# A change to a kernel

A Trainium2 kernel in raw Bass. Each change is traced through the code before it is run; then its result is given, and at the end why.

## The inputs

From the reference program:

~~~python
D_MODEL = 1024
BATCH = 1
SEQ = 256
DEPTH = 1
N_HEADS = 8
HEAD_DIM = 64
ATTN_WIDTH = N_HEADS * HEAD_DIM
MOBA_BLOCK = 256
MOBA_TOPK = 3
MOBA_Q_CHUNK = 64
POOL_WINDOWS = (2, 4, 8, 16)
POOL_GROUPS = len(POOL_WINDOWS)
POOL_WIDTH = D_MODEL // 2
POOL_GROUP_WIDTH = POOL_WIDTH // POOL_GROUPS
N_BRANCHES = 2
IN_WIDTH = 3 * ATTN_WIDTH + POOL_WIDTH + N_BRANCHES * D_MODEL
REL_BUCKETS = 32
REL_MAX_DIST = 128
N_EXPERT_GROUPS = 4
EXPERTS_PER_GROUP = 8
N_EXPERTS = N_EXPERT_GROUPS * EXPERTS_PER_GROUP
EXPERT_TOPK = 2
D_EXPERT = D_MODEL // 2
N_MOD = 6
EPS = 1e-6
NEG_INF = -1e30
DEPTH_2 = 2
HGRN_WIDTH = D_MODEL // 4
HGRN_HEADS = HGRN_WIDTH // HEAD_DIM
HGRN_CHUNK = 64
FOURIER_WIDTH = D_MODEL // 4
FOURIER_GROUPS = FOURIER_WIDTH // HEAD_DIM
ATTN_WIDTH_2 = D_MODEL // 2
ATTN_HEADS = ATTN_WIDTH_2 // HEAD_DIM
MIX_WIDTH = HGRN_WIDTH + FOURIER_WIDTH + ATTN_WIDTH_2
DILATED_PATTERNS = ((128, 1), (512, 4), (2048, 16))
ROPE_THETA = 10000.0
D_FF = 4 * D_MODEL
def setup_inputs(seed=0):
    out = dict(first_inputs(seed))
    for name, value in second_inputs(seed + 1).items():
        if name != "x":
            out[name + "_2"] = value
    return out
def setup_inputs(seed=0):
    import zlib
    import numpy as np
    out = dict(_drawn_inputs(seed))
    spreads = {}
    factors = {'norm1_g': 3.507,
     'b_gate': 8.0,
     'rel_bias': 2.692,
     'b_router_group': 8.0,
     'b_router_expert': 6.841,
     'attn_norm_w_2': 3.903,
     'hgrn_lower_bounds_2': 4.699,
     'final_norm_w_2': 2.698}
    for name, (base, spread) in spreads.items():
        noise = np.random.default_rng([zlib.crc32(name.encode()), seed]).standard_normal(out[name].shape)
        drawn = base * np.exp(spread * noise) if base else spread * noise
        out[name] = jnp.asarray(drawn.astype(out[name].dtype))
    for name, factor in factors.items():
        out[name] = (out[name] * factor).astype(out[name].dtype)
    return out
~~~

## The kernel

This version passes the check below. Parts that the changes do not touch are left out, as marked.

~~~python
import concourse.bass as bass
import concourse.mybir as mybir
import numpy as np
from concourse.alu_op_type import AluOpType as ALU
F32 = mybir.dt.float32
I32 = mybir.dt.int32
ACT = mybir.ActivationFunctionType
AX = mybir.AxisListType
P = 128
D = 1024
S = 256
KC = D // P
# ... lines 13 to 88 left out
    m[:, 1, NM - 1] = (r // BLOCK == t // BLOCK) & (r >= t)
    put("hmask", m)
    a = np.zeros((4, S, S))
    for g, w in enumerate(WINDOWS):
        for t in pos:
            lo = max(t + 1 - w, 0)
            a[g, lo:t + 1, t] = 1.0 / (t + 1 - lo)
            a[g, t, t] -= 1.0
    put("pool_a", a.reshape(4, ST, P, S).transpose(2, 0, 1, 3))
    return c
def slot_constants():
    row = np.arange(P)
    tri = (row[:, None] < row[None]).astype(np.float32)
    slots = np.arange(1, SLOTS + 1, dtype=np.float32)
    return np.concatenate([tri, np.broadcast_to(slots, (P, SLOTS))], 1)
def bias_table():
    m = np.arange(NB_ROW)
    n = np.maximum(m - (P - 1), 0)
    nf = np.maximum(n, 1).astype(np.float32)
    big = 16 + (np.log(nf / np.float32(16)) / np.float32(np.log(8.0)) * np.float32(16)).astype(np.int32)
    b = np.where(n < 16, n, np.minimum(big, BUCKETS - 1))
    t = np.zeros((BUCKETS + 1, NB_ROW), np.float32)
    past = m >= P - 1
    t[b[past], m[past]] = 1.0
    t[BUCKETS, ~past] = NEG
    return t
T_EXP = T_ADA + T_IN + T_BRANCH + T_OUT
T_LAYERS = T_EXP + NE * T_EXPERT
# ... lines 117 to 123 stand in the diff
    for t in range(N_TILES):
        n = t % R if t < T_EXP else (t - T_EXP) % (R + RX) if t < T_LAYERS else (t - T_LAYERS) % RL
        slot.append(n)
        use.append(uses.get(n, 0))
        before.append(last.get(n, -1))
        uses[n], last[n] = use[-1] + 1, t
    return slot, use, before
SLOT, USE, BEFORE = slots()
SEMS = ("x_in prm_in prm_late ones_set cst_in late_in tab_in pos_in pool_in row_out bias_in mask_in slots_in result_out slots_freed ada_freed "
        "cact_ready cact_spread ada_rows ada_acc squares sq_added recip root h_scaled h_shifted trig_ready rope_ready lb_diff lb_exp lb_step "
        "dve_step shift_routed rms_ready route_exp_in route_exp_out picked most_known x_moe xw x_out "
        "row_max row_exp prob mixed1 "
        "mix_half o_half col_a col_b pick_ready pickw_ready gathered x_dve gy_act gy_dve "
        "silu_done act_ready act_turned a_copied put_turned put_ready last_scattered "
        "over_ready over_filled over_diag over_cb over_cbs over_gate over_up over_silu over_mul over_a over_done over_h "
        "sig_ready forget log_in log_f keys cum_ready "
        "ex_in ex_out decay pair_half_0 pair_half_1 far_out at_ready at_sum placed o_square o_scaled hg_ready q_turned k_turned rot_b rot_a rot_ready folded "
        "last_recip last_root h_last score_max score_exp prob_ready hid_ready relu_done first_product sum_ready sum_used diff_ready x_down two_added").split()
class Count:
    def __init__(self, sem):
        self.sem, self.n = sem, 0
    def up(self, ins):
        ins.then_inc(self.sem, 1)
        self.n += 1
        return ins
class Use:
    def __init__(self, n, use, ap):
        self.n, self.use, self.ap = n, use, ap
class G:
    def __init__(self, nc, ctx, dram, out):
        self.nc, self.dram, self.out = nc, dram, out
        sem = lambda n: ctx.enter_context(nc.semaphore(n))
        self.s = {n: sem(n) for n in SEMS}
        self.slot_filled = [sem(f"slot_filled_{i}") for i in range(R + RX)]
        self.bank_full = [sem(f"bank_full_{i}") for i in range(8)]
        self.bank_free = [sem(f"bank_free_{i}") for i in range(8)]
        self.step = Count(self.s["dve_step"])
# ... lines 161 to 164 left out
        self.owed = 0
# ... lines 166 to 197 left out
    def take(self, e, key, n=None):
# ... lines 199 to 201 left out
        u = self.at[key] = Use(n, self.fills[n], self.bank[n][:, :])
# ... lines 203 to 208 left out
    def full(self, e, *key):
        u = self.at[key]
        e.wait_ge(self.bank_full[u.n], u.use + 1)
        return u.ap
    def read(self, key, ins):
        return ins.then_inc(self.bank_free[self.at[key].n], 1)
    def evac(self, e, *key):
        u = self.at[key]
        e.wait_ge(self.bank_free[u.n], u.use + 1)
    def last(self, u, ins):
        return ins.then_inc(self.bank_full[u.n], 1)
    def filled(self, e, t):
        e.wait_ge(self.slot_filled[SLOT[t]], 16 * (USE[t] + 1))
        return self.ring[SLOT[t]]
    def hand_back(self, ins):
        if self.owed:
            ins.then_inc(self.s["slots_freed"], 1)
            self.owed -= 1
        return ins
    def after(self, e):
        if self.step.n:
            e.wait_ge(self.step.sem, self.step.n)
# ... lines 231 to 233 left out
        self.add, self.causal, self.out, self.pbuf, self.ptbuf = add, causal, out, pbuf, ptbuf
# ... lines 235 to 239 left out
def memory(g):
# ... lines 241 to 267 left out
    g.sq = g.gate[:, 0:KC * S].rearrange("p (k t) -> p k t", k=KC)
# ... lines 269 to 298 left out
    g.sq2 = g.chunks("sq2", 8)
    g.rs2, g.scr2 = g.area("rs2", S)[:, :], g.area("scr2", S)[:, :]
# ... lines 301 to 306 left out
    g.xw = g.m_all[:, 0:KC * S].rearrange("p (k t) -> p k t", k=KC)
# ... lines 308 to 311 left out
    near = g.sq2.rearrange("p h t -> p (h t)")
# ... lines 313 to 320 left out
    g.hid = g.chunks("hid", 32)
    g.sums = [g.ring[RL + n] for n in range(2)]
    g.cq_turned, g.ck_turned = (g.ring[RL][:, n * 4 * S:(n + 1) * 4 * S].rearrange("p (c t) -> p c t", c=4) for n in range(2))
    near_cols = g.sq2.rearrange("p h t -> p (h t)")
    apart = lambda a, n: a[:, n * 512:(n + 1) * 512].rearrange("p (k t) -> p k t", k=4)
    g.h_diff = [apart(near_cols, n) for n in range(3)]
    rest = [apart(a, n) for a in (g.ring[RL + 2], g.ring[RL + 3], g.m_all[:, KC * S:2 * KC * S]) for n in range(4)]
    g.hid_diff = [rest[3 * b:3 * b + 3] for b in range(4)]
    g.pair_a, g.pair_c = g.AL[:, 0:256], g.AL[:, 256:768]
    g.t1_last = apart(near_cols, 3)
# ... lines 331 to 353 left out
def layer_tile(l, j):
    return T_LAYERS + l * T_LAYER + j
# ... lines 356 to 363 left out
    if old in ADA_TILES:
        sp.wait_ge(g.s["ada_freed"], ADA_TILES.index(old) + 1)
    elif old < T_EXP:
        sp.wait_ge(g.s["slots_freed"], OTHER_TILES.index(old) + 1)
    elif T_EXP <= old < T_LAYERS:
        n = old - T_EXP
        sp.wait_ge(g.s["col_b" if n % 2 else "col_a"], n // 2 + 1)
    else:
        sp.wait_ge(g.s["slots_freed"], len(OTHER_TILES) + old - T_LAYERS + 1)
def sp_program(sp, g):
    w = g.dram["weights"]
    sp.dma_start(g.x_t[:, :], g.dram["x"]).then_inc(g.s["x_in"], 16)
    for t in range(T_LAYERS):
        slot_free(sp, g, t)
        sp.dma_start(g.ring[SLOT[t]][:, :], w[t]).then_inc(g.slot_filled[SLOT[t]], 16)
    sp.wait_ge(g.s["most_known"], 1)
    most = sp.value_load(g.most[0:1, 0:1])
    with sp.If(most > CAP):
        with sp.Fori(0, PAIRS) as i:
            for ex in range(2):
                sp.wait_ge(g.s["over_done"], i * 2 + (ex + 1))
                for n in range(T_EXPERT):
                    t = T_EXP + 4 * (n // 2) + 2 * (n % 2) + ex
                    sp.dma_start(g.ring[n][:, :], w[bass.ds(i * 12 + t, 1)].rearrange("a p f -> (a p) f")).then_inc(g.s["over_filled"], 16)
        sp.wait_ge(g.s["over_done"], NE + 1)
    for t in range(T_LAYERS, N_TILES):
        slot_free(sp, g, t)
# ... lines 391 to 400 stand in the diff
    for k in range(last + 1):
        ins = e.matmul(u.ap[:, 0:S], g.c("ones"), sq[:, k, :], start=k == 0, stop=k == last)
    g.last(u, ins)
def pe_norm_last(e, g):
    u = g.take(e, ("ss", 6))
    for k in (0, KC - 2, KC - 1):
        if k == 0:
            e.wait_ge(g.s["sq_added"], ADDED[6])
        else:
            e.wait_ge(g.s["squares"], SQUARES[6] + k + 1)
        ins = e.matmul(u.ap[:, 0:S], g.c("ones"), g.sq2[:, k, :], start=k == 0, stop=k == KC - 1)
    g.last(u, ins)
def pe_norm_two(e, g):
    u = g.take(e, ("ss", 2))
    for n, sq in enumerate((g.sq2, g.sq3)):
        e.wait_ge(g.s["two_added"], n + 1)
# ... lines 417 to 423 stand in the diff
        ready(k)
        ins = e.matmul(u.ap[:, 0:S], w[:, k * width + j * P:k * width + (j + 1) * P], acts[:, k, :], start=k == 0, stop=k == kc - 1)
        if k < kc - 1:
            g.hand_back(ins)
    g.last(u, ins)
def pe_tokens(e, g, key, w, acts, ready):
    for tt in range(ST):
        u = g.take(e, (*key, tt))
        for k in range(KC):
            ready(k)
            ins = e.matmul(u.ap[:, 0:256], acts[:, k, tt * P:(tt + 1) * P], w[:, k * 256:(k + 1) * 256], start=k == 0, stop=k == KC - 1)
            if k < KC - 1:
                g.hand_back(ins)
        g.last(u, ins)
def pe_scores(e, g, A, c):
    for qt in range(ST):
        for j in range(2):
            lo, nk = DH * j, A.keys(qt)
            u = g.take(e, (A.name, "s", c, j, qt))
            A.qk_ready(e, c)
            g.last(u, e.matmul(u.ap[:, 0:nk], A.q[lo:lo + DH, c, qt * P:(qt + 1) * P], A.k[lo:lo + DH, c, 0:nk], start=True, stop=True))
def pe_turn(e, g, A, c):
    for j in range(2):
        u = g.take(e, (A.name, "t", c, j))
        e.wait_ge(g.s["prob"], A.base + 4 * c + 2 * j + 2)
        for n, (kt, qt) in enumerate(A.pieces()):
            pr = A.pbuf[(4 * c + 2 * j + qt) % 8]
# ... lines 451 to 473 left out
def pe_ada_rows(e, g, i):
    w = g.filled(e, ada_tile(FRONT[i]))
# ... lines 476 to 496 left out
def pe_unread(e, g, n):
    e.wait_ge(g.s["ones_set"], 1)
    twice = g.c("ones").unsqueeze(1).to_broadcast([P, 2, P])
    for i in range(n):
        e.matmul(g.bank[5][:, 0:S].rearrange("p (n t) -> p n t", n=2), g.c("ones"), twice, start=True, stop=True)
def pe_first(e, g, A):
# ... lines 503 to 505 left out
    def part(j, ks):
        w = g.filled(e, in_tile(j))
        for jj in range(2):
            if ks[0] == 0:
                qk[j, jj] = g.take(e, ("qk", 2 * j + jj))
            u = qk[j, jj]
            for k in ks:
                h_ready(e, g, 0, k)
                ins = e.matmul(u.ap[:, 0:S], w[:, k * 256 + jj * P:k * 256 + (jj + 1) * P], g.h[:, k, :], start=k == 0, stop=k == KC - 1)
                if k < KC - 1 and (k, jj) != (ks[0], 0):
# ... lines 516 to 518 left out
        if ks[-1] == KC - 1:
            g.owed += 1
# ... lines 521 to 527 left out
    pe_norm_added(e, g, 0)
# ... lines 529 to 556 left out
    for j in range(4):
        w = g.filled(e, in_tile(4 + j))
        pe_tokens(e, g, ("vu", j), w, g.h, ready)
        g.owed += 1
# ... lines 561 to 565 left out
    for j in range(8):
        w = g.filled(e, in_tile(8 + j))
        for jj in range(2):
            pe_chunk(e, g, ("gate", 2 * j + jj), w, jj, 256, KC, g.h, ready)
        g.owed += 1
# ... lines 571 to 588 left out
    for j in range(2):
        w = g.filled(e, branch_tile(j))
        for jj in range(4):
            pe_chunk(e, g, ("attn", 4 * j + jj), w, jj, 512, 4, g.att, lambda k: g.evac(e, "a", "m", k))
        g.owed += 1
        if j:
            pe_ada_step(e, g, 20)
    for j in range(2):
        w = g.filled(e, branch_tile(2 + j))
        for jj in range(4):
            pe_chunk(e, g, ("pool", 4 * j + jj), w, jj, 512, 4, g.pol, lambda k: g.evac(e, "pol", k))
        g.owed += 1
        if not j:
            pe_ada_step(e, g, 21)
    for j in range(4):
        w = g.filled(e, branch_tile(4 + j))
        for jj in range(2):
            pe_chunk(e, g, ("out", 2 * j + jj), w, jj, 256, KC, g.h, lambda k: e.wait_ge(g.s["mixed1"], k + 1), (2 * j + jj) % 4)
        g.owed += 1
# ... lines 608 to 613 left out
def pe_logits(e, g, k):
    e.wait_ge(g.s["h_scaled"], KC + k + 1)
    for tt in range(ST):
        u = g.take(e, ("z", tt), 4 + tt) if k == 0 else g.at["z", tt]
        ins = e.matmul(u.ap[:, 0:36], g.xs[:, k, tt * P:(tt + 1) * P], g.p("w_router", k * 36, 36), start=k == 0, stop=k == KC - 1)
# ... lines 619 to 622 left out
def pe_turn_tokens(e, g, n, bank):
    u = g.take(e, ("h_tok", n), bank)
    for j in range(4):
        k, tt = 4 * (n % 2) + j, n // 2
        e.wait_ge(g.s["h_scaled"], KC + k + 1)
        ins = e.transpose(u.ap[:, j * P:(j + 1) * P], g.xs[:, k, tt * P:(tt + 1) * P], g.c("ident"))
    g.last(u, ins)
def pe_keep_busy(e, g, n):
    u = g.take(e, ("unread",), 6)
    e.wait_ge(g.s["h_scaled"], 2 * KC)
    for i in range(n):
        ins = e.matmul(u.ap[:, 0:512], g.xs[:, 0, 0:P], g.xs[:, 0:2, :], start=True, stop=True)
    g.last(u, ins)
def pe_route(e, g):
# ... lines 637 to 642 left out
    for tt in range(ST):
        ins = e.matmul(u.ap[:, tt:tt + 1], g.sq[:, 0, tt * P:(tt + 1) * P], g.c("ones", 0, 1), start=tt == 0, stop=True, skip_group_check=True)
# ... lines 645 to 666 left out
def pe_columns(e, g, tile, bank, blocks, stat, first, last):
    pair = [g.filled(e, tile + ex) for ex in range(2)]
# ... lines 669 to 676 left out
    for oc in range(KC):
        ins = e.matmul(g.bank[4 + oc // 2][:, (oc % 2) * S:(oc % 2 + 1) * S], gy[:, oc * P:(oc + 1) * P], put[:, :],
                       start=p == oc % 2 == 0, stop=False, skip_group_check=True)
        if p == PAIRS - 1 and oc % 2 == 1:
            ins.then_inc(g.s["last_scattered"], 1)
def pe_experts(e, g):
    s = g.s
    assert g.owed == 0
# ... lines 685 to 754 left out
        for oc in range(KC):
# ... lines 756 to 761 left out
def pe_layer(e, g, l):
# ... lines 763 to 765 left out
    raw = lambda which: lambda k: e.wait_ge(s["xw"], KC * (2 * l + which) + k + 1)
    def project(tile, oc):
        w = g.filled(e, layer_tile(l, tile))
        for jj in range(2):
            pe_chunk(e, g, ("in", l, oc + jj), w, jj, 256, KC, g.h, ready)
        g.owed += 1
    def tokens(tile, j):
        w = g.filled(e, layer_tile(l, tile))
        pe_tokens(e, g, ("av", l, j), w, g.h, ready)
        g.owed += 1
    for tile in range(2):
        w = g.filled(e, layer_tile(l, tile))
        for jj in range(2):
            pe_chunk(e, g, ("in", l, 4 + 2 * tile + jj), w, jj, 256, KC, g.xw, raw(0))
            if tile == jj == 0 and l:
                pe_norm_added(e, g, n)
            if tile == 0 and jj == 1 and l == 0:
                pe_norm_two(e, g)
        g.owed += 1
# ... lines 785 to 789 left out
    w = g.filled(e, layer_tile(l, 6))
    pe_chunk(e, g, ("in", l, 14), w, 0, 256, KC, g.h, ready)
    pe_hgrn(e, g, l, 0, 1)
    pe_chunk(e, g, ("in", l, 15), w, 1, 256, KC, g.h, ready)
    g.owed += 1
# ... lines 795 to 806 left out
        ins = e.matmul(u.ap[:, c * S:(c + 1) * S], g.c("headones"), g.tmp4[:, c, :], start=True, stop=True)
# ... lines 808 to 816 left out
        g.last(u, ins)
    g.cycle, g.turn = range(4), 0
    out = []
    pe_layer_scores(e, g, l, 1)
    pe_layer_turn(e, g, l, 0)
    pe_layer_scores(e, g, l, 2, (6, 7))
    pe_out_first(e, g, l, out)
    pe_layer_turn(e, g, l, 1)
    pe_layer_mix(e, g, l, 0)
    pe_layer_scores(e, g, l, 3)
    pe_out_first(e, g, l, out)
    pe_layer_turn(e, g, l, 2)
    pe_layer_mix(e, g, l, 1)
    pe_out_first(e, g, l, out)
    pe_layer_turn(e, g, l, 3)
    pe_layer_mix(e, g, l, 2)
    pe_out_first(e, g, l, out)
    pe_layer_mix(e, g, l, 3)
    g.cycle, g.turn = range(8), 0
    for j in range(4):
        w = g.filled(e, layer_tile(l, 12 + j))
        for jj in range(2):
            for k in range(4, KC):
                g.evac(e, "m", l, k - 4)
                ins = e.matmul(out[j].ap[:, jj * S:(jj + 1) * S], w[:, k * 256 + jj * P:k * 256 + (jj + 1) * P], g.mix[:, k, :],
                               start=False, stop=k == KC - 1, skip_group_check=True)
                if k < KC - 1:
# ... lines 844 to 861 stand in the diff
def quarters(w):
    v = w[:, :].rearrange("p (j k i c) -> p j k i c", j=2, k=4, i=2)
    return [[v[:, j, :, i, :] for j in range(2)] for i in range(2)]
def token_quarters(a):
    return [[a[:, 4 * j:4 * j + 4, t * P:(t + 1) * P] for t in range(2)] for j in range(2)]
def seven_block(l, i):
    if i < UPS:
        return ("up7", l, i), 0, 1
    mp = (i - UPS) // 4
# ... lines 871 to 880 stand in the diff
    if b == 0:
        for n in range(2):
            g.take(e, (*key, n))
    x, y = (g.at[(*key, n)] for n in range(2))
    e.wait_ge(g.s["diff_ready"], 5 * l + (1 if i < UPS else b + 2))
    def product(u, at, a, act, first):
        for k in range(4):
            ins = e.matmul(u.ap[:, at * P:(at + 1) * P], a[:, k, :], act[:, k, :], start=k == 0 and (of == 1 or (b == 0 and first)),
                           stop=k == 3 and b == of - 1, skip_group_check=of > 1)
            if k < 3:
                g.hand_back(ins)
        return ins
    product(x, 0, a11, b11, True)
    e.wait_ge(g.s["sum_ready"], SEVENS * l + i + 1)
    product(x, 2, s2, t2, False)
    product(y, 0, s1, t1, True)
    product(y, 1, s3, t3, False)
    product(y, 2, s4, b22, False).then_inc(g.s["sum_used"], 1)
    ins = product(x, 1, a12, b21, False)
    if b == of - 1:
        g.last(x, ins)
    ins = product(y, 3, a22, t4, False)
    if b == of - 1:
        g.last(y, ins)
    g.owed += 1
def pe_hgrn(e, g, l, dr, c):
    if c == 0:
        e.wait_ge(g.s["decay"], 16 * (2 * l + dr + 1))
        kt, qt = (0, 1) if dr == 0 else (1, 0)
# ... lines 910 to 1001 left out
def pe_out_first(e, g, l, out):
    j = len(out)
    w = g.filled(e, layer_tile(l, 12 + j))
    u = g.take(e, ("lout", l, j), 4 + j)
    for jj in range(2):
        for k in range(4):
# ... lines 1008 to 1011 left out
            e.matmul(u.ap[:, jj * S:(jj + 1) * S], w[:, k * 256 + jj * P:k * 256 + (jj + 1) * P], g.mix[:, k, :],
                     start=k == jj == 0, stop=False, skip_group_check=True)
# ... lines 1014 to 1028 left out
def act_norm(e, g, n, x, ready, sq, rs, scr):
    for k in range(KC):
        ready(k)
        e.activation(sq[:, k, :], x[:, k, :], ACT.Square).then_inc(g.s["squares"], 1)
    act_root(e, g, n, rs, scr)
def act_root(e, g, n, rs, scr):
    e.wait_ge(g.s["recip"], RECIPS[n])
    e.activation(rs, scr, ACT.Sqrt).then_inc(g.s["root"], 1)
# ... lines 1037 to 1050 left out
        ps = g.full(e, A.name, "m", c - 2)
# ... lines 1052 to 1054 left out
    ps = g.full(e, "rows", i)
# ... lines 1056 to 1059 left out
def act_first(e, g, A):
# ... lines 1061 to 1068 left out
    for j in range(4):
        e.activation(g.sq[:, 2 * j:2 * j + 2, :], g.x[:, 2 * j:2 * j + 2, :], ACT.Square).then_inc(s["squares"], 1)
    act_ada_rows(e, g, 0)
    act_ada_rows(e, g, 1)
    act_root(e, g, 0, g.rs, g.scr)
    for m in range(4):
# ... lines 1075 to 1078 left out
        for k in (2 * m, 2 * m + 1):
            e.wait_ge(s["h_scaled"], k + 1)
            e.activation(g.h[:, k, :], g.h[:, k, :], ACT.Identity, bias=g.mod[:, k:k + 1]).then_inc(s["h_shifted"], 1)
    e.dma_start(g.cst[:, P:early], g.dram["cst"][:, P:early]).then_inc(s["cst_in"], 16)
    e.dma_start(g.posi[:, :], g.dram["pos"].to_broadcast([P, S])).then_inc(s["pos_in"], 16)
    e.dma_start(g.tab[0:BUCKETS, :], g.dram["tab"][0:BUCKETS, :]).then_inc(s["tab_in"], 16)
    e.dma_start(g.tab_neg[0:HEADS, :], g.dram["tab"][BUCKETS:BUCKETS + 1, :].to_broadcast([HEADS, NB_ROW])).then_inc(s["tab_in"], 16)
# ... lines 1086 to 1089 left out
    for oc in range(8):
        ps = g.full(e, "qk", oc)
# ... lines 1092 to 1103 left out
        for oc in (2 * j, 2 * j + 1):
# ... lines 1105 to 1108 left out
        ps = g.full(e, "dif", gr)
        g.read(("dif", gr), e.copy(g.pbuf[gr], ps[:, 0:S]))
    for gr in range(4):
        ps = g.full(e, "pol", gr)
        g.read(("pol", gr), e.mul(g.pol[:, gr, :], ps[:, 0:S], g.p("pool_scale", gr, 1)))
    e.activation(g.small[:, 44:45], g.c("ones", 0, 1), ACT.Sqrt)
    for k in range(KC):
        g.evac(e, "out", k)
        e.activation(g.sq[:, k, :], g.x[:, k, :], ACT.Square).then_inc(s["squares"], 1)
    g.evac(e, "ss", 1)
    e.activation(g.rms, g.rms, ACT.Sqrt).then_inc(s["root"], 1)
# ... lines 1120 to 1150 left out
def act_layer(e, g, l):
    s = g.s
    if l == 0:
        for k in range(KC):
            e.wait_ge(s["x_moe"], k + 1)
            e.activation(g.sq2[:, k, :], g.x[:, k, :], ACT.Square).then_inc(s["squares"], 1)
            e.activation(g.sq3[:, k, :], g.x[:, k, :], ACT.Square, scale=g.p("gf", k, 1)).then_inc(s["squares"], 1)
        e.wait_ge(s["recip"], 3)
        e.activation(g.r1, g.inv1, ACT.Sqrt).then_inc(s["root"], 1)
        act_root(e, g, 2, g.rs2, g.scr2)
    else:
        act_norm(e, g, 4, g.x, lambda k: act_down(e, g, 0, k), g.sq2, g.rs2, g.scr2)
    def evict(oc):
        ps = g.full(e, "in", l, oc)[:, 0:S]
# ... lines 1165 to 1190 left out
    for oc in range(10, 14):
# ... lines 1192 to 1199 left out
    for oc in (2, 3):
# ... lines 1201 to 1212 left out
    for c in range(2):
        ps = g.full(e, "o", l, c)[:, 0:S]
        e.wait_ge(g.s["o_half"], 2 * l + c + 1)
        g.read(("o", l, c), e.copy(o[:, c, :], ps))
        g.evac(e, "o", l, c)
        e.activation(g.tmp4[:, c, :], o[:, c, :], ACT.Square).then_inc(s["o_square"], 1)
    for c in range(2):
        ps = g.full(e, "V", l, c)[:, 0:S]
        e.wait_ge(s["ex_in"], 32 * (l + 1))
        g.read(("V", l, c), e.copy(g.V[:, c, :], ps))
    act_layer_exp(e, g, l, 0)
    e.wait_ge(s["o_scaled"], 2 * l + 1)
    e.activation(inv, g.tmp4[:, 2:4, :], ACT.Sqrt).then_inc(s["root"], 1)
    tokens(2)
    for c in range(2):
        ps = g.full(e, "four", l, c)[:, 0:S]
        e.wait_ge(s["decay"], 32 * (l + 1))
        g.read(("four", l, c), e.copy(g.mix[:, 2 + c, :], ps))
    act_layer_exp(e, g, l, 1)
    act_layer_turn(e, g, l, 0)
    act_layer_exp(e, g, l, 2)
    act_layer_turn(e, g, l, 1)
    act_layer_mix(e, g, l, 0)
    act_layer_exp(e, g, l, 3)
    act_layer_turn(e, g, l, 2)
    act_layer_mix(e, g, l, 1)
    act_layer_turn(e, g, l, 3)
    act_layer_mix(e, g, l, 2)
# ... lines 1241 to 1250 stand in the diff
        e.wait_ge(s["relu_done"], UPS * l + i + 1)
        e.activation(two, two, ACT.Square).then_inc(s["hid_ready"], 1)
def act_first_product(e, g, key):
    x = g.full(e, *key, 0)
    e.copy(g.one_a, x[:, 0:P]).then_inc(g.s["first_product"], 1)
# ... lines 1256 to 1265 stand in the diff
        g.evac(e, "in", l, 10 + 4 * which + c)
    if l:
        e.wait_ge(g.s["sum_used"], SEVENS * l)
    for q in range(4):
        to = q ^ 1
        e.dma_start(dst[32 * to:32 * to + 32, :, :], src[32 * q:32 * q + 32, :, :]).then_inc(g.s["k_turned" if which else "q_turned"], 16)
def act_layer_exp(e, g, l, c):
    for h in (2 * c, 2 * c + 1):
        m, total = g.small[:, 4 * h:4 * h + 2], g.small[:, 4 * h + 2:4 * h + 4]
        e.wait_ge(g.s["score_max"], 8 * l + h + 1)
        for qt in range(ST):
            pr = g.prob[h % 4][:, qt * S:(qt + 1) * S]
            e.activation(pr, pr, ACT.Exp, bias=m[:, qt:qt + 1], accum_out=total[:, qt:qt + 1]).then_inc(g.s["score_exp"], 1)
def act_layer_turn(e, g, l, c):
    for h in (2 * c, 2 * c + 1):
        ps = g.full(e, "t", l, h)
        if h >= 4:
            g.full(e, "m", l, c - 2)
            e.wait_ge(g.s["mix_half"], 4 * (l + 1) + c - 1)
        g.read(("t", l, h), e.copy(g.prob_t[h % 4], ps))
def act_layer_mix(e, g, l, c):
    ps = g.full(e, "m", l, c)
    e.wait_ge(g.s["mix_half"], 4 * (l + 1) + c + 1)
    g.read(("m", l, c), e.copy(g.mix[:, 4 + c, :], ps[:, 0:S]))
def act_decay(e, g, l, dr, lv):
    u = NL * (2 * l + dr) + lv
    X = g.mix[:, 2 * (u % 2):2 * (u % 2) + 2, :]
# ... lines 1293 to 1298 left out
        ps = g.full(e, "far", l, dr, j)
        e.copy(g.AL[:, (4 * dr + 2 * j) * P:(4 * dr + 2 * j + 2) * P], ps[:, 0:2 * P]).then_inc(g.s["far_out"], 1)
        g.read(("far", l, dr, j), e.copy(AT[rows, j, :, :, 1 - dr, :], ps[rows, S:2 * S].rearrange("p (c s x) -> p c s x", c=2, s=ST)))
def act_program(e, g):
# ... lines 1303 to 1306 left out
        ps = g.full(e, "h_tok", n)
# ... lines 1308 to 1318 left out
    for k in range(KC):
        act_down(e, g, 1, k)
        e.activation(g.sq2[:, k, :], g.x[:, k, :], ACT.Square).then_inc(g.s["squares"], 1)
    for tt in range(ST):
        t = slice(tt * P, (tt + 1) * P)
        e.wait_ge(g.s["last_recip"], tt + 1)
        e.activation(g.rs2[:, t], g.scr2[:, t], ACT.Sqrt).then_inc(g.s["last_root"], 1)
# ... lines 1326 to 1329 left out
def dve_inv(e, g, key, ps, scr, n, scaled, done):
    ins = e.tensor_scalar(scr, ps, 1.0 / n, EPS, ALU.mult, ALU.add)
    g.read(key, ins)
    g.evac(e, *key)
    e.reciprocal(scr, scr).then_inc(g.s[done], 1)
def dve_norm(e, g, n, scale, h, rs, scr):
    ps = g.full(e, "ss", n)
    dve_inv(e, g, ("ss", n), ps[:, 0:S], scr, D, None, "recip")
def dve_scale(e, g, n, scale, h, rs, roots):
    e.wait_ge(g.s["root"], roots)
    for k in range(KC):
        e.scalar_tensor_tensor(out=h[:, k, :], in0=g.x[:, k, :], scalar=scale[:, k:k + 1], in1=rs, op0=ALU.mult,
                               op1=ALU.mult).then_inc(g.s["h_scaled"], 1)
# ... lines 1343 to 1356 left out
    ps = g.full(e, A.name, "s", c, j, qt)
# ... lines 1358 to 1361 left out
def dve_one_prob(e, g, A, s):
    pr, total = A.pbuf[s % 8][:, 0:A.keys(s % 2)], g.small[:, 2 * s + 1:2 * s + 2]
    e.wait_ge(g.s["row_exp"], A.base + s + 1)
    g.step.up(e.reciprocal(total, total))
    g.after(e)
    e.tensor_scalar(pr, pr, total, None, ALU.mult).then_inc(g.s["prob"], 1)
def dve_ada(e, g, n):
    w = g.filled(e, ada_tile(n))
    o = g.acc[n % 2][:, :]
    g.full(e, "ada", FRONT[n - 2] if n < 10 else n - 2)
    g.step.up(e.tensor_scalar(o, w[:, 0:256], g.cact[:, 0:1], None, ALU.mult))
    for k in range(1, KC):
        g.after(e)
        ins = e.scalar_tensor_tensor(out=o, in0=w[:, k * 256:(k + 1) * 256], scalar=g.cact[:, k:k + 1], in1=o, op0=ALU.mult, op1=ALU.add)
        if k < KC - 1:
            g.step.up(ins)
    ins.then_inc(g.s["ada_acc"], 1)
def dve_ada_bias(e, g, n):
    ps = g.full(e, "ada", n)
    g.read(("ada", n), e.tensor_tensor(g.mod[:, 2 * n:2 * n + 2], ps[:, 0:2], g.p("b_ada", 2 * n, 2), ALU.add))
def dve_first(e, g, A):
    s, step = g.s, g.step
    e.wait_ge(s["cact_ready"], 1)
    e.tensor_copy(g.spread, g.cact[:, :].unsqueeze(2).to_broadcast([P, KC, 32])).then_inc(s["cact_spread"], 1)
    e.wait_ge(s["prm_in"], 16)
    dve_bounds_first(e, g)
    for j in range(1, 4):
        dve_add_squares(e, g, 0, j, 2, g.sq)
    dve_norm(e, g, 0, None, g.h, g.rs, g.scr)
    for m in range(4):
# ... lines 1392 to 1394 left out
        two = slice(2 * m, 2 * m + 2)
        step.up(e.scalar_tensor_tensor(out=g.sc1[:, two], in0=g.mod[:, 8 + 2 * m:10 + 2 * m], scalar=1.0, in1=g.p("g1", 2 * m, 2),
                                       op0=ALU.add, op1=ALU.mult))
        g.after(e)
        e.wait_ge(s["root"], 1)
        for k in (2 * m, 2 * m + 1):
            e.scalar_tensor_tensor(out=g.h[:, k, :], in0=g.x[:, k, :], scalar=g.sc1[:, k:k + 1], in1=g.rs, op0=ALU.mult,
                                   op1=ALU.mult).then_inc(s["h_scaled"], 1)
# ... lines 1403 to 1406 left out
    ps = g.full(e, "row")
# ... lines 1408 to 1425 left out
    e.tensor_tensor(g.shift_parts.rearrange("p (k r) -> p k r", k=KC), g.p("w_router").rearrange("p (k r) -> p k r", k=KC),
                    g.mod[:, 24:32].unsqueeze(2).to_broadcast([P, KC, 36]), ALU.mult).then_inc(s["shift_routed"], 1)
# ... lines 1428 to 1431 left out
    for oc in range(KC):
# ... lines 1433 to 1438 left out
        ps = g.full(e, "attn", oc)
# ... lines 1440 to 1442 left out
    for oc in range(KC):
        if oc == 4:
            dve_ada_bias(e, g, 21)
        ps = g.full(e, "pool", oc)
# ... lines 1447 to 1451 left out
    step.up(e.scalar_tensor_tensor(out=g.sc2[:, :], in0=g.mod[:, 32:40], scalar=1.0, in1=g.p("g2"), op0=ALU.add, op1=ALU.mult))
    sc2_done = step.n
    for oc in range(KC):
        if oc in (0, 2):
            dve_ada(e, g, 22 + oc // 2)
        if oc > 1:
            dve_add_squares(e, g, 1, oc - 1, 1, g.sq)
        ps = g.full(e, "out", oc)
        g.read(("out", oc), e.scalar_tensor_tensor(out=g.x[:, oc, :], in0=ps[:, 0:S], scalar=g.mod[:, 16 + oc:17 + oc], in1=g.x[:, oc, :],
                                                   op0=ALU.mult, op1=ALU.add))
        if oc == 0:
            e.wait_ge(step.sem, sc2_done)
        g.evac(e, "out", oc)
        e.tensor_scalar(g.xs[:, oc, :], g.x[:, oc, :], g.sc2[:, oc:oc + 1], None, ALU.mult).then_inc(s["h_scaled"], 1)
        if oc in (3, 5):
            dve_ada_bias(e, g, 21 + oc // 2)
    dve_add_squares(e, g, 1, KC - 1, 1, g.sq)
    ps = g.full(e, "ss", 1)
    g.read(("ss", 1), e.tensor_scalar(g.rms, ps[:, 0:ST], 1.0 / D, EPS, ALU.mult, ALU.add))
    e.wait_ge(s["root"], 2)
    e.reciprocal(g.rms, g.rms).then_inc(s["rms_ready"], 1)
    e.sem_inc(s["recip"], 1)
def dve_angles(e, g):
    s, step = g.s, g.step
# ... lines 1476 to 1482 left out
    def d(ins):
        step.up(ins)
        g.after(e)
# ... lines 1486 to 1500 left out
def dve_bounds_first(e, g):
    s, step = g.s, g.step
    raw, m, e0 = g.p("lb_raw"), g.small[:, 48:52], g.small[:, 52:60]
    def d(ins):
        step.up(ins)
        g.after(e)
    d(e.tensor_tensor(m, raw[:, 0:4], raw[:, 4:8], ALU.max))
    d(e.tensor_tensor(e0[:, 0:4], raw[:, 0:4], m, ALU.subtract))
    e.tensor_tensor(e0[:, 4:8], raw[:, 4:8], m, ALU.subtract).then_inc(s["lb_diff"], 1)
def dve_bounds(e, g):
    s, step = g.s, g.step
    lb, m, e0, total = g.lb, g.small[:, 48:52], g.small[:, 52:60], g.small[:, 60:64]
    def d(ins):
        step.up(ins)
        g.after(e)
    step.up(e.tensor_tensor(g.gfw[:, :], g.p("gf"), g.p("layer", 0, KC), ALU.mult))
# ... lines 1517 to 1526 left out
def dve_route(e, g):
    s, step, rt = g.s, g.step, g.rt
# ... lines 1529 to 1531 left out
    bc = lambda a, n: a.unsqueeze(2).to_broadcast([P, ST, n])
# ... lines 1533 to 1537 left out
    def d(ins):
        step.up(ins)
        g.after(e)
    for tt in range(ST):
        ps = g.full(e, "z", tt)
# ... lines 1543 to 1548 left out
    first4 = g.c("first4").unsqueeze(1).to_broadcast([P, ST, GROUPS])
    first32 = g.c("first32").unsqueeze(1).to_broadcast([P, ST, NE])
# ... lines 1551 to 1557 left out
    oh4 = goh3.unsqueeze(3).to_broadcast([P, ST, GROUPS, PER_GROUP])
# ... lines 1559 to 1575 left out
    ps = g.full(e, "rank")
# ... lines 1577 to 1590 left out
    ps = g.full(e, "count")
# ... lines 1592 to 1596 left out
def dve_picks(e, g, p, dst, weighted, done):
# ... lines 1598 to 1604 left out
    ins.then_inc(g.s[done], 1)
def dve_slots_in(e, g, p, bank):
    for half in range(2):
        e.wait_ge(g.s["gathered"], 2 * p + half + 1)
        e.tensor_tensor(g.x_s[:, 512 * half:512 * half + 512].rearrange("p (k t) -> p k t", k=4),
                        g.bank[bank + half][:, :].rearrange("p (k t) -> p k t", k=4),
                        g.mod[:, 24 + 4 * half:28 + 4 * half].unsqueeze(2).to_broadcast([P, 4, P]), ALU.add).then_inc(g.s["x_dve"], 1)
# ... lines 1612 to 1650 left out
def dve_rs_scaled(e, g, n):
    e.wait_ge(g.s["root"], ROOTS[n])
    e.wait_ge(g.s["xw"], KC * (n - 1))
    for k in range(KC):
        e.tensor_tensor(g.h[:, k, :], g.xw[:, k, :], g.rs2, ALU.mult).then_inc(g.s["h_scaled"], 1)
def dve_add_two(e, g):
    added = [0, 0]
    for j in range(1, 4):
        for n, sq in enumerate((g.sq2, g.sq3)):
            e.wait_ge(g.s["squares"], SQUARES[2] + 4 * j + 3 + n)
            if j > 1:
                e.wait_ge(g.step.sem, added[n])
            g.step.up(e.tensor_tensor(sq[:, 0:2, :], sq[:, 0:2, :], sq[:, 2 * j:2 * j + 2, :], ALU.add))
            added[n] = g.step.n
    for n, sq in enumerate((g.sq2, g.sq3)):
        e.wait_ge(g.step.sem, added[n])
        e.tensor_tensor(sq[:, 0, :], sq[:, 0, :], sq[:, 1, :], ALU.add).then_inc(g.s["two_added"], 1)
def dve_norm_two(e, g):
    ps = g.full(e, "ss", 2)
    g.step.up(e.tensor_scalar(g.inv1, ps[:, 0:S], 1.0 / D, EPS, ALU.mult, ALU.add))
    g.after(e)
    e.reciprocal(g.inv1, g.inv1).then_inc(g.s["recip"], 1)
    e.wait_ge(g.s["recip"], 3)
    ins = e.scalar_tensor_tensor(out=g.inv12, in0=ps[:, S:2 * S], scalar=1.0 / D, in1=g.inv1, op0=ALU.mult, op1=ALU.mult)
    g.read(("ss", 2), ins)
    g.evac(e, "ss", 2)
    g.step.up(e.tensor_scalar(g.inv12, g.inv12, EPS, None, ALU.add))
    g.after(e)
    g.step.up(e.reciprocal(g.inv12, g.inv12))
    g.after(e)
    e.tensor_tensor(g.scr2, g.inv12, g.inv1, ALU.mult).then_inc(g.s["recip"], 1)
def dve_add_squares(e, g, n, j, per, sq=None):
    e.wait_ge(g.s["squares"], SQUARES[n] + j + 1)
    if j > 1:
        g.after(e)
    sq = g.sq2 if sq is None else sq
    to = sq[:, 0:per, :]
    ins = e.tensor_tensor(to, to, sq[:, j * per:(j + 1) * per, :], ALU.add)
    if j == (KC // per - 1 if n < 6 else KC - 3):
        ins.then_inc(g.s["sq_added"], 1)
    else:
        g.step.up(ins)
def dve_layer(e, g, l):
    s, step = g.s, g.step
# ... lines 1695 to 1701 left out
    else:
        dve_norm(e, g, n, None, g.h, g.rs2, g.scr2)
    e.wait_ge(s["root"], ROOTS[n])
    for c in range(4):
        if c == 2:
            dve_rs_scaled(e, g, n)
        ps = g.full(e, "in", l, 4 + c)
        g.read(("in", l, 4 + c), e.tensor_tensor(g.sg[:, c, :], ps[:, 0:S], g.rs2, ALU.mult))
# ... lines 1710 to 1718 left out
    lead = g.c("ones", 0, 1).to_broadcast([P, S])
    e.wait_ge(s["log_f"], l + 1)
    for c in range(4):
        rev = slice(None, None, -1) if c >= 2 else slice(None)
        e.tensor_tensor_scan(out=g.cum[:, c, rev], data0=lead, data1=g.sg[:, c, rev], initial=0.0, op0=ALU.mult,
                             op1=ALU.add).then_inc(s["cum_ready"], 1)
    dve_decay(e, g, l, 0)
    dve_pairs(e, g, l, 0)
    dve_decay(e, g, l, 1)
    if l == 0:
        for k in range(KC):
            e.scalar_tensor_tensor(out=g.x[:, k, :], in0=g.x[:, k, :], scalar=g.p("gf", k, 1), in1=g.r1, op0=ALU.mult,
                                   op1=ALU.mult).then_inc(s["x_out"], 1)
    dve_pairs(e, g, l, 1)
    e.wait_ge(s["at_ready"], 16 * (l + 1))
    e.tensor_tensor(g.D[1], g.D[0], g.D[1], ALU.add).then_inc(s["at_sum"], 1)
    cos, sin = (g.rope[:, o:o + S].unsqueeze(1).to_broadcast([P, 2, S]) for o in (0, S))
    for i in range(4):
        c = 2 * (i % 2)
        s2, r2 = (g.cq if i < 2 else g.ck)[:, c:c + 2, :], (g.cq_turned if i < 2 else g.ck_turned)[:, c:c + 2, :]
        e.wait_ge(s["q_turned" if i < 2 else "k_turned"], 64 * (l + 1))
        e.tensor_tensor(r2, r2, sin, ALU.mult).then_inc(s["rot_b"], 1)
        e.tensor_tensor(s2, s2, cos, ALU.mult).then_inc(s["rot_a"], 1)
        e.wait_ge(s["rot_b"], 4 * l + i + 1)
        e.wait_ge(s["rot_a"], 4 * l + i + 1)
        e.tensor_tensor(s2, s2, r2, ALU.add).then_inc(s["rot_ready"], 1)
    dve_layer_score(e, g, l, 0)
    dve_layer_score(e, g, l, 1)
    o, inv = g.sg[:, 0:2, :], g.sg[:, 2:4, :]
    ps = g.full(e, "os", l)[:, 0:2 * S].rearrange("p (c t) -> p c t", c=2)
# ... lines 1749 to 1755 stand in the diff
    e.tensor_tensor(g.mix[:, 0:2, :], o, g.gs, ALU.mult).then_inc(s["hg_ready"], 1)
    for h in range(2, 8):
        dve_layer_score(e, g, l, h)
        if h > 2:
            dve_layer_prob(e, g, l, h - 1)
    dve_layer_prob(e, g, l, 7)
    for j in range(4):
        ps = g.full(e, "lout", l, j)
        xs = g.x[:, 2 * j:2 * j + 2, :]
        if l == 0 and j == 0:
            e.wait_ge(s["x_out"], KC)
        g.read(("lout", l, j), e.tensor_tensor(xs, xs, ps.rearrange("p (c t) -> p c t", c=2), ALU.add))
# ... lines 1768 to 1801 stand in the diff
                dve_add_squares(e, g, 4 + 2 * l, 4, 1)
# ... lines 1803 to 1809 stand in the diff
                if oc > 0:
# ... lines 1811 to 1834 stand in the diff
        e.wait_ge(g.s["sum_used"], SEVENS * l + i - 1)
    g.step.up(e.tensor_tensor(s1, a21, a22, ALU.add))
    first = g.step.n
    g.step.up(e.tensor_tensor(s3, a11, a21, ALU.subtract))
    e.wait_ge(g.step.sem, first)
    g.step.up(e.tensor_tensor(s2, s1, a11, ALU.subtract))
    g.after(e)
    e.tensor_tensor(s4, a12, s2, ALU.subtract).then_inc(g.s["sum_ready"], 1)
def dve_differences(e, g, a, diff, t1=None):
    (b11, b12), (b21, b22) = token_quarters(a)
    t2, t3, t4 = diff
    g.step.up(e.tensor_tensor(t3, b22, b12, ALU.subtract))
    g.after(e)
    t1 = b12 if t1 is None else t1
    g.step.up(e.tensor_tensor(t1, b12, b11, ALU.subtract))
    g.after(e)
    g.step.up(e.tensor_tensor(t2, b22, t1, ALU.subtract))
    g.after(e)
    e.tensor_tensor(t4, b21, t2, ALU.subtract).then_inc(g.s["diff_ready"], 1)
def dve_seven(e, g, key, n, out):
    two = lambda a: a.rearrange("p (n t) -> p n t", n=2)
    twice = lambda a: a.unsqueeze(1).to_broadcast([P, 2, P])
    x = g.full(e, *key, 0)
    e.wait_ge(g.s["first_product"], n)
    g.read((*key, 0), e.tensor_tensor(two(out[:, 0:256]), twice(g.one_a), two(x[:, P:3 * P]), ALU.add))
    g.evac(e, *key, 0)
    y = g.full(e, *key, 1)
    g.step.up(e.tensor_tensor(two(g.pair_a), twice(out[:, P:2 * P]), two(y[:, 0:2 * P]), ALU.add))
    g.after(e)
    g.step.up(e.tensor_tensor(out[:, P:3 * P], g.pair_a, y[:, 2 * P:4 * P], ALU.add))
    g.read((*key, 1), e.tensor_tensor(out[:, 3 * P:4 * P], g.pair_a[:, P:2 * P], y[:, 0:P], ALU.add))
# ... lines 1866 to 1872 left out
    ps = g.full(e, "s", l, h)
# ... lines 1874 to 1876 left out
def dve_layer_prob(e, g, l, h):
    total = g.small[:, 4 * h + 2:4 * h + 4]
    e.wait_ge(g.s["score_exp"], 16 * l + 2 * h + 2)
    g.step.up(e.reciprocal(total, total))
    g.after(e)
    for qt in range(ST):
        pr = g.prob[h % 4][:, qt * S:(qt + 1) * S]
        ins = e.tensor_scalar(pr, pr, total[:, qt:qt + 1], None, ALU.mult)
# ... lines 1885 to 1893 left out
def dve_decay_gap(e, g, l, dr, lv):
# ... lines 1895 to 1897 left out
    if lv >= HALVED:
        e.wait_ge(s["decay"], 2 * u - 2)
        for c in range(2):
            cv, o = (a.rearrange("p (n h) -> p n h", h=BLOCK) for a in (g.cum[:, 2 * dr + c, :], X[:, c, :]))
            mid = cv[:, :, 1 + dr:2 + dr].to_broadcast([P, S // BLOCK, BLOCK])
# ... lines 1903 to 1908 left out
    mid = (cv[:, :, 0, hh - 1:hh] if dr == 0 else cv[:, :, 1, 0:1]).to_broadcast([P, nb, hh])
# ... lines 1910 to 1955 left out
def dve_last(e, g):
    s = g.s
    ps = g.full(e, "ss", 6)
    for tt in range(ST):
        t = slice(tt * P, (tt + 1) * P)
        g.step.up(e.tensor_scalar(g.scr2[:, t], ps[:, t], 1.0 / D, EPS, ALU.mult, ALU.add))
    for tt in range(ST):
        t = slice(tt * P, (tt + 1) * P)
        g.after(e)
        e.reciprocal(g.scr2[:, t], g.scr2[:, t]).then_inc(s["last_recip"], 1)
    for tt in range(ST):
# ... lines 1967 to 1969 left out
        e.tensor_tensor(half, g.xw[:, :, t], g.rs2[:, t].unsqueeze(1).to_broadcast([P, KC, P]), ALU.mult).then_inc(s["h_last"], 1)
def dve_program(e, g):
# ... lines 1972 to 1976 left out
    for k in range(KC + 1):
# ... lines 1978 to 1982 left out
        if k:
            e.wait_ge(g.s["x_moe"], k)
            e.tensor_scalar(g.xw[:, k - 1, :], g.x[:, k - 1, :], g.gfw[:, k - 1:k], None, ALU.mult).then_inc(g.s["xw"], 1)
# ... lines 1986 to 2005 left out
def pool_fold(e, g, l):
    for c in range(2):
        g.evac(e, "in", l, 8 + c)
    up, down = g.uT[:, :, 1:P], g.uT[:, :, S - 1:P:-1]
    e.tensor_copy(g.fold[:, :, :, 0], g.uT.rearrange("p c (n t) -> p c n t", n=2)[:, :, :, 0]).then_inc(g.s["folded"], 1)
    e.tensor_tensor(g.fold[:, :, 0, 1:P], up, down, ALU.add).then_inc(g.s["folded"], 1)
    e.tensor_tensor(g.fold[:, :, 1, 1:P], up, down, ALU.subtract).then_inc(g.s["folded"], 1)
# ... lines 2013 to 2094 left out
~~~

## The check

Each version is built for the chip and then run in the instruction-level simulator with its race detector on. The run must end, and the outputs must be finite and agree with the reference within bounds. A version can fail by a data race, a semaphore race, a deadlock, NaN or inf, wrong values, a read of memory that it has not written, or a refusal by the build. The simulator fills memory that was never written with NaN and refuses most reads of bytes that still belong to an earlier tile.

## Change 1, to the kernel above

~~~diff
--- before.py
+++ after.py
@@ -117,7 +117,8 @@
 PAIRS = NE // 2
 RX = 4
 RL = 8
-UPS = 14
+PLAIN = 1
+UPS = 16 - PLAIN
 SEVENS = UPS + 15
 def slots():
     slot, use, before, last, uses = [], [], [], {}, {}
@@ -391,10 +392,10 @@
         sp.dma_start(g.ring[SLOT[t]][:, :], w[t]).then_inc(g.slot_filled[SLOT[t]], 16)
 SQUARES = {0: 0, 1: 4, 2: 12, 3: 28, 4: 32, 5: 40, 6: 44}
 RECIPS = {0: 1, 1: 2, 2: 4, 3: 5, 4: 6, 5: 7, 6: 8}
-ROOTS = {0: 1, 1: 2, 2: 4, 3: 6, 4: 7, 5: 9, 6: 10}
+ROOTS = {0: 1, 1: 2, 2: 4, 4: 6}
 ADDED = {0: 1, 1: 2, 3: 3, 4: 4, 5: 5, 6: 6}
 def pe_norm_added(e, g, n):
-    sq = g.sq2 if n else g.sq
+    sq = {0: g.sq, 3: g.h, 5: g.h}.get(n, g.sq2)
     u = g.take(e, ("ss", n))
     e.wait_ge(g.s["sq_added"], ADDED[n])
     last = 0 if n in (4, 6) else 1
@@ -417,7 +418,7 @@
         ins = e.matmul(u.ap[:, n * S:(n + 1) * S], g.c("ones"), sq[:, 0, :], start=True, stop=True)
     g.last(u, ins)
 def h_ready(e, g, n, k):
-    e.wait_ge(g.s["h_shifted" if n < 2 else "h_scaled"], KC * n + k + 1)
+    e.wait_ge(g.s["h_shifted" if n < 2 else "h_scaled"], KC * (n if n < 2 else 1 + n // 2) + k + 1)
 def pe_chunk(e, g, key, w, j, width, kc, acts, ready, bank=None):
     u = g.take(e, key, bank)
     for k in range(kc):
@@ -844,18 +845,16 @@
                     g.hand_back(ins)
         g.last(out[j], ins)
         g.owed += 1
-    for j in range(2):
-        w = g.filled(e, layer_tile(l, 16 + j))
-        for jj in range(2):
-            oc = 2 * j + jj
-            pe_chunk(e, g, ("up", l, oc), w, jj, 256, KC, g.xw, raw(1))
-            if oc == 0:
-                pe_norm_added(e, g, n + 1)
-        g.owed += 1
+    w = g.filled(e, layer_tile(l, 16))
+    for jj in range(2):
+        pe_chunk(e, g, ("up", l, jj), w, jj, 256, KC, g.xw, raw(1))
+    g.owed += 1
     for i in range(SEVENS):
         pe_seven(e, g, l, i)
-    w = g.filled(e, layer_tile(l, 18 + SEVENS))
-    e.wait_ge(s["hid_ready"], UPS * (l + 1))
+        if i == 1:
+            pe_norm_added(e, g, n + 1)
+    w = g.filled(e, layer_tile(l, 16 + PLAIN + SEVENS))
+    e.wait_ge(s["hid_ready"], 16 * (l + 1))
     for jj in range(2):
         pe_chunk(e, g, ("down", l, jj), w, jj, 256, KC, g.hid[:, 24:32, :], lambda k: None)
     g.owed += 1
@@ -871,10 +870,10 @@
     return ("down7", l, mp), (i - UPS) % 4, 4 if mp < 3 else 3
 def pe_seven(e, g, l, i):
     key, b, of = seven_block(l, i)
-    w = g.filled(e, layer_tile(l, 18 + i))
+    w = g.filled(e, layer_tile(l, 16 + PLAIN + i))
     (a11, a12), (a21, a22) = quarters(w)
     s1, s2, s3, s4 = (g.sums[i % 2][:, n * 512:(n + 1) * 512].rearrange("p (k c) -> p k c", k=4) for n in range(4))
-    (b11, t1), (b21, b22) = token_quarters(g.h if i < UPS else g.hid[:, 8 * b:8 * b + 8, :])
+    (b11, t1), (b21, b22) = token_quarters(g.xw if i < UPS else g.hid[:, 8 * b:8 * b + 8, :])
     t2, t3, t4 = g.h_diff if i < UPS else g.hid_diff[b]
     if i >= UPS and b == 3:
         t1 = g.t1_last
@@ -1241,10 +1240,14 @@
     act_layer_mix(e, g, l, 3)
     for j in range(4):
         g.evac(e, "lout", l, j)
-        e.activation(g.sq2[:, 2 * j:2 * j + 2, :], g.x[:, 2 * j:2 * j + 2, :], ACT.Square).then_inc(s["squares"], 1)
-    act_root(e, g, 3 + 2 * l, g.rs2, g.scr2)
+        e.activation(g.h[:, 2 * j:2 * j + 2, :], g.x[:, 2 * j:2 * j + 2, :], ACT.Square).then_inc(s["squares"], 1)
+    for jj in range(2):
+        ps = g.full(e, "up", l, jj)[:, 0:S]
+        g.read(("up", l, jj), e.activation(g.hid[:, jj, :], ps, ACT.Relu))
+        g.evac(e, "up", l, jj)
+    e.activation(g.hid[:, 0:2, :], g.hid[:, 0:2, :], ACT.Square).then_inc(s["hid_ready"], 1)
     for i in range(UPS):
-        two = g.hid[:, 4 + 2 * i:6 + 2 * i, :]
+        two = g.hid[:, 2 + 2 * i:4 + 2 * i, :]
         act_first_product(e, g, ("up7", l, i))
         g.evac(e, "up7", l, i, 1)
         e.activation(two, two, ACT.Relu).then_inc(s["relu_done"], 1)
@@ -1256,10 +1259,7 @@
 def act_down(e, g, l, k):
     if k % 2 == 0:
         act_first_product(e, g, ("down7", l, k // 2))
-    if k < 6:
-        e.wait_ge(g.s["x_down"], 3 * l + k // 2 + 1)
-    else:
-        g.evac(e, "down", l, k - 6)
+    e.wait_ge(g.s["x_down"], 5 * l + (k // 2 if k < 6 else k - 3) + 1)
 def act_turn_halves(e, g, l, which):
     src, dst = ((g.cq, g.cq_turned), (g.ck, g.ck_turned))[which]
     for c in range(4):
@@ -1749,7 +1749,7 @@
     dve_inv(e, g, ("os", l), ps, g.tmp4[:, 2:4, :], DH, None, "o_scaled")
     dve_layer_prob(e, g, l, 0)
     dve_layer_prob(e, g, l, 1)
-    e.wait_ge(s["root"], 5 + 3 * l)
+    e.wait_ge(s["root"], 5 + 2 * l)
     e.tensor_tensor(o, o, inv, ALU.mult).then_inc(s["o_scaled"], 1)
     e.wait_ge(s["o_scaled"], 2 * l + 2)
     g.evac(e, "in", l, 3)
@@ -1768,34 +1768,28 @@
         g.evac(e, "lout", l, j)
         for k in (2 * j, 2 * j + 1):
             e.tensor_scalar(g.xw[:, k, :], g.x[:, k, :], scale2[:, k:k + 1], None, ALU.mult).then_inc(s["xw"], 1)
-        if j > 1:
-            dve_add_squares(e, g, n + 1, j - 1, 2)
-    dve_add_squares(e, g, n + 1, 3, 2)
-    dve_weight_sums(e, g, l, 0)
+        if 1 <= j <= 2:
+            dve_weight_sums(e, g, l, j - 1)
+    e.wait_ge(s["xw"], KC * (2 * l + 2))
+    dve_differences(e, g, g.xw, g.h_diff)
+    for j in range(1, 4):
+        dve_add_squares(e, g, n + 1, j, 2, g.h)
     dve_norm(e, g, n + 1, None, g.h, g.rs2, g.scr2)
-    dve_rs_scaled(e, g, n + 1)
-    e.wait_ge(s["h_scaled"], KC * (n + 2))
-    dve_differences(e, g, g.h, g.h_diff)
-    for oc in range(4):
-        ps = g.full(e, "up", l, oc)
-        g.read(("up", l, oc), e.tensor_tensor(g.hid[:, oc, :], ps[:, 0:S], g.rs2, ALU.mult))
-    for oc in range(4):
-        g.evac(e, "up", l, oc)
-        ins = e.scalar_tensor_tensor(out=g.hid[:, oc, :], in0=g.hid[:, oc, :], scalar=0.0, in1=g.hid[:, oc, :], op0=ALU.max,
-                               op1=ALU.mult)
-    step.up(ins)
-    chunks_done = step.n
     last, w1 = (g.p("gf2"), 0) if l else (g.prm, PRM["layer"][0] + 16)
-    dve_weight_sums(e, g, l, 1)
     for i in range(SEVENS):
         key, b, of = seven_block(l, i)
         if i < UPS:
-            dve_seven(e, g, key, (UPS + 4) * l + i + 1, g.hid[:, 4 + 2 * i:6 + 2 * i, :].rearrange("p c t -> p (c t)"))
+            dve_seven(e, g, key, (UPS + 4) * l + i + 1, g.hid[:, 2 + 2 * i:4 + 2 * i, :].rearrange("p c t -> p (c t)"))
         elif b == of - 1:
             mp = (i - UPS) // 4
             dve_seven(e, g, key, (UPS + 4) * l + UPS + mp + 1, g.pair_c)
             g.evac(e, *key, 1)
             two = g.x[:, 2 * mp:2 * mp + 2, :].rearrange("p c t -> p (c t)")
+            e.wait_ge(s["recip"], RECIPS[n + 1])
+            both = g.pair_c.rearrange("p (c t) -> p c t", c=2)
+            g.after(e)
+            step.up(e.tensor_tensor(both, both, g.scr2.unsqueeze(1).to_broadcast([P, 2, S]), ALU.mult))
+            g.after(e)
             ins = e.tensor_tensor(two, two, g.pair_c, ALU.add)
             if mp == 3:
                 step.up(ins)
@@ -1803,7 +1797,7 @@
                 dve_add_squares(e, g, 4 + 2 * l, 5, 1)
                 continue
             ins.then_inc(s["x_down"], 1)
-            e.wait_ge(s["x_down"], 3 * l + mp + 1)
+            e.wait_ge(s["x_down"], 5 * l + mp + 1)
             for oc in (2 * mp, 2 * mp + 1):
                 e.tensor_scalar(g.xw[:, oc, :], g.x[:, oc, :], last[:, w1 + oc:w1 + oc + 1], None, ALU.mult).then_inc(s["xw"], 1)
             for oc in (2 * mp - 2, 2 * mp - 1):
@@ -1811,24 +1805,24 @@
                     dve_add_squares(e, g, 4 + 2 * l, oc, 1)
         if i + 2 < SEVENS:
             dve_weight_sums(e, g, l, i + 2)
-        if i in (2, 6, 10, 13):
+        if i in (3, 7, 11, 14):
             done = i // 4
-            if done == 0:
-                e.wait_ge(step.sem, chunks_done)
-            e.wait_ge(s["hid_ready"], UPS * l + 4 * done + 2)
+            e.wait_ge(s["hid_ready"], 16 * l + 4 * done + 4)
             dve_differences(e, g, g.hid[:, 8 * done:8 * done + 8, :], g.hid_diff[done], g.t1_last if done == 3 else None)
     for jj in range(2):
         k = KC - 2 + jj
         ps = g.full(e, "down", l, jj)
         g.after(e)
-        g.read(("down", l, jj), e.tensor_tensor(g.x[:, k, :], g.x[:, k, :], ps[:, 0:S], ALU.add))
+        g.read(("down", l, jj), e.tensor_tensor(g.pair_a, ps[:, 0:S], g.scr2, ALU.mult))
         g.evac(e, "down", l, jj)
+        e.tensor_tensor(g.x[:, k, :], g.x[:, k, :], g.pair_a, ALU.add).then_inc(s["x_down"], 1)
+        e.wait_ge(s["x_down"], 5 * l + 4 + jj)
         e.tensor_scalar(g.xw[:, k, :], g.x[:, k, :], last[:, w1 + k:w1 + k + 1], None, ALU.mult).then_inc(s["xw"], 1)
     for k in (KC - 2, KC - 1):
         if l == 0:
             dve_add_squares(e, g, 4, k, 1)
 def dve_weight_sums(e, g, l, i):
-    w = g.filled(e, layer_tile(l, 18 + i))
+    w = g.filled(e, layer_tile(l, 16 + PLAIN + i))
     (a11, a12), (a21, a22) = quarters(w)
     s1, s2, s3, s4 = (g.sums[i % 2][:, n * 512:(n + 1) * 512].rearrange("p (k c) -> p k c", k=4) for n in range(4))
     if i >= 2 or l:
~~~

### Trace

1. The hunks in the diff's order.
- Constants: `UPS` goes from 14 to 15, `PLAIN = 1`, and `SEVENS` goes from 29 to 30.
- `ROOTS` loses 3, 5 and 6. `pe_norm_added` reads `g.h` for n = 3 and 5.
- `h_ready` is renumbered for `h_scaled`.
- `pe_layer`: one plain "up" tile instead of two, still on `g.xw`; "ss" n+1 moves after seven 1; the `hid_ready` bound becomes 16(l+1).
- `pe_seven`: up products read `g.xw` quarters instead of `g.h`; tile index is `16 + PLAIN + i`.
- ScalarE: squares go into `g.h`, no third root, plain up relu and square move here, `hid` offset is 2+2i.
- `act_down`: waits on `x_down` at 5 per layer.
- VectorE: root bound 5+2l.
- VectorE: differences are taken from `g.xw`; the `rs2` scaling of h is gone; down results are multiplied by `scr2`; the differences of `hid` come at i = 3, 7, 11, 14.
- `dve_weight_sums`: tile index.

2. Algebra. Up is now unnormalised, and relu squared of it carries a missing factor rs². `dve_norm` leaves the reciprocal of mean square plus eps in `g.scr2`, which is rs² itself. Multiplying `pair_c` and the "down" banks by `scr2` restores it, and no root is needed. This closes.

3. Tile counts. Old: 16 + 2 + 29 + 1 = 48. New: 16 + 1 + 30 + 1 = 48. The final down tile is at 16 + 1 + 30 = 47, formerly 18 + 29 = 47. The host packing is left out, so its use of `UPS` cannot be settled here.

4. Root counts. Layer 0 has roots 3 and 4 (n = 2), then `inv` makes 5. Layer 1 has n = 4 making 6, then `inv` makes 7. `5 + 2 * l` gives 5 and 7, and `ROOTS[4]` is 6. `dve_last` waits on `last_root` separately in the printed ScalarE code. Agrees.

5. `h_scaled`: first norm 8, MoE 16, n = 2 ends at 24, n = 4 ends at 32. `1 + n // 2` gives bases 16 and 24. `dve_rs_scaled` waits `xw` for 8(n−1), which is 8 and 24. Increments of `xw` are 8 at the start, 16 after lout, 24 after down and 32 after the second lout. The new wait `KC * (2 * l + 2)` is 16, then 32. Agrees.

6. `hid_ready`: one for the plain pair and 15 for the sevens, so 16 a layer. At i = 3 the wait is 4: the plain pair plus i = 0, 1, 2, covering hid chunks 0 to 7. At i = 14 it is 16, covering chunks 24 to 31. `diff_ready` stays at five a layer: one from xw, four from hid. Closed.

7. `x_down`: mp = 0, 1, 2 give 3, the two closing chunks give 4 and 5. `act_down` waits k = 6 at 5l+4 and k = 7 at 5l+5, and VectorE waits `5 * l + 4 + jj`. The rewrite of `pair_a` at jj = 1 follows that wait on the add that read it. Closed.

8. Could the later "ss" deadlock? PE runs up (2 banks), seven 0 (2), seven 1 (2), then "ss". VectorE raises sums 1 and 2 and `diff_ready` before `dve_norm` waits for "ss". ScalarE's squares wait only on lout, and its up evictions only on PE. No printed wait closes a cycle.

9. ScalarE's overwrite of `g.h`: it follows `g.evac(e, "lout", l, j)`, whose increment comes from a VectorE read that waited for PE's last lout matmul. The Trainium skill's TensorE page says matmuls start and complete in program order, so earlier PE readers of `g.h` are done. Closed for PE.

10. Now `dve_differences(e, g, g.xw, g.h_diff)`. No `t1` is passed, so `t1 = b12 if t1 is None else t1` makes t1 the quarter b12 itself. `token_quarters` gives b12 = `a[:, 0:4, 128:256]`. So `e.tensor_tensor(t1, b12, b11, ALU.subtract)` overwrites `g.xw[:, 0:4, 128:256]` in place. `pe_seven` agrees with that: it names that quarter `t1` in `(b11, t1), (b21, b22)`.

11. Who else reads those bytes as plain x? `pe_chunk(e, g, ("up", l, jj), w, jj, 256, KC, g.xw, raw(1))`, as `acts[:, k, :]` over all 256 tokens, k = 0 to 7, for jj = 0 and then again for jj = 1. In layer 0, PE waits `xw` ≥ 9 for k = 0, up to `xw` ≥ 16 for k = 7. The jj = 1 pass therefore starts k = 0 to 3 only after `xw` has reached 16.

12. VectorE side. After the last scaled chunk it waits `xw` ≥ 16, issues t3 = b22 − b12, waits for its own step, then writes t1. So both sides are released by the same value of `xw`. Does anything make VectorE wait for the plain up matmuls? `g.full(e, "up", ...)` has gone from VectorE and now stands on ScalarE. The bank waits before are `full` and `evac` on "lout", which PE finishes before "up". `dve_differences` is printed whole and waits only on `g.step`.

13. Could the weight sums supply the order? They run at j = 1 and 2, before the write, with i = 0 and 1. They wait on the filling of layer tiles 17 and 18. With `(t - T_LAYERS) % RL` and RL = 8 those slots last held tiles 9 and 10, so SP waited for the hand-back of those, not of tile 16. `if i >= 2 or l:` skips the `sum_used` wait in layer 0; in layer 1 it asks for `SEVENS * l + i - 1`, which is products of layer 0. Neither is later than "up".

14. Compare the old arrangement. The in-place difference was on `g.h`, which in this phase was read only by the sevens, behind `diff_ready`; the plain chunks read the untouched `g.xw`. For `hid[24:32]`, which the plain "down" reads too, a separate `g.t1_last` is passed. The new xw call has the same double use and no separate t1.

15. Timing. PE must still run twelve matmuls (jj = 1, k = 0 to 7 among them) around and after `xw` = 16, and may be delayed by the fill of tile 16. VectorE's write comes one 512-element subtraction later. Overlap or the wrong order is possible, with nothing forbidding either. When the write comes first, plain chunks 0 and 1 of hid get finite wrong values for tokens 128 to 255.

16. A later overwrite of xw at mp = 0 follows `g.full` on down7, behind all up reads in PE order. That one is safe.

17. Weighing. The counts, the algebra and the bank order hold. The fault is the unordered pair: PE's read of `g.xw[:, 0:4, 128:256]` in the plain "up" chunks against VectorE's in-place t1. It occurs first in layer 0, and the race detector should report it before any comparison of values. Forecast: a data race in SBUF.

Verdict before the run: it fails with a data race (chance of passing: 4 in 100).

### Result

The version failed with a data race.

~~~text
RaceCondition: Single-core race (core 0)
WRITE(hm_120) without proper synchronization with prior op READ(hm_120) which is PE instruction #2418, but this WRITE is only synchronized with PE instructions through #2409.
Prior Instruction I-3969 :  PE Matmult wait:S[xw]>=9 out=[dt.float32@bank1_set:[[512, 128], [1, 256]]] in=[dt.float32@hm_120_set:[[4096, 128], [1, 256]], dt.float32@ring0_set+128:[[2048, 128], [1, 128]]] start_tensor_calc=True stop_tensor_calc=False tile_size=(128, 128) tile_position=(0, 0) 
Current Instruction I-8751 : DVE TensorTensor wait:S[dve_step]>=220 out=[dt.float32@hm_120_set+128:[[4096, 128], [256, 4], [1, 128]]] in=[dt.float32@hm_120_set+128:[[4096, 128], [256, 4], [1, 128]], dt.float32@hm_120_set:[[4096, 128], [256, 4], [1, 128]]] op=AluOpType.subtract  update:S[dve_step]++1
~~~

## Trying a fix

Steps 10 to 12 found it. The write I-8751 is the in-place t1 on `g.xw`, named `hm_120`; the read I-3969, PE #2418, is a plain "up" matmul behind `xw` ≥ 9. VectorE is ordered only after PE #2409. A wait on the second chunk's bank supplies the order.

~~~diff
--- before.py
+++ after.py
@@ -1772,4 +1772,5 @@
             dve_weight_sums(e, g, l, j - 1)
     e.wait_ge(s["xw"], KC * (2 * l + 2))
+    g.full(e, "up", l, 1)
     dve_differences(e, g, g.xw, g.h_diff)
     for j in range(1, 4):
~~~

The increment of `bank_full` that VectorE now awaits sits on the last plain "up" matmul, so every PE read of `g.xw` in both chunks precedes the overwrite, in both layers. PE needs only `xw`, tile 16 and free banks to get there, so no cycle appears; the bank stays ScalarE's to free. The remaining risk is the left-out host packing, a hidden overlap under the early weight sums or the new homes of the squares, or numerical error. Chance of passing: 83 in 100.

The patched version passed the check.

The run confirms that the wait on `("up", l, 1)` orders the overwrite, and that nothing hidden fails; the patched version was not run on a chip. It cures the fault, with slightly more order than needed: t3 only reads, and the last four matmuls read chunks 4 to 7, outside t1. VectorE now starts these differences only after both plain "up" chunks; its scaling of `g.xw` and the first weight sums may still run beside them. A wait inside `dve_differences` for this call, just before the t1 write, would hold less; that form was not run.

## Why change 1 failed

The rule, from the code and the message: an in-place write must wait for every reader of the old bytes, and two engines released by one count are not ordered with each other by that count alone. Before the change the in-place call was on `g.h`, while the plain chunks read `g.xw`. A chip would be at risk too: the Trainium skill's architecture page calls unsynced access to the same memory a real hazard.

The trace in hindsight. Steps 10 to 14 decided it and hold. Step 15 is inexact in "PE must still run twelve matmuls": those sure to come after `xw` = 16 are k = 7 of jj = 0 and the eight of jj = 1, nine. Step 4 is inexact on `last_root`: the printed ScalarE code only raises it, and the wait in `dve_last` is not among the printed lines. The finding rests on neither. The pass of the patched version closes, in the simulator, the doubts of steps 3 to 9 about tile counts, semaphore bounds, the later "ss" and the overwrite of `g.h`, and with them the host packing that step 3 left open.

To carry over. When a helper that works in place is pointed at another buffer, list every remaining reader of that buffer and look for a wait that puts the write after each.
